# A change to a kernel

A Trainium2 kernel in raw Bass for eight cores. Each change is traced through the code before it is run; then its result is given, and at the end why.

## The inputs

From the reference program:

~~~python
D_MODEL = 1024
BATCH = 8
SEQ = 4096
DEPTH = 1
DEC_BATCH = 2
DEC_SEQ = 8192
GRID_W = 64
MIX_WIDTH = D_MODEL
ATTN_WIDTH = MIX_WIDTH // 2
FOURIER_WIDTH = MIX_WIDTH - ATTN_WIDTH
HEAD_DIM = 64
N_Q_HEADS = ATTN_WIDTH // HEAD_DIM
N_KV_HEADS = 2
GQA_GROUP = N_Q_HEADS // N_KV_HEADS
KV_WIDTH = N_KV_HEADS * HEAD_DIM
N_FOURIER_GROUPS = 4
FOURIER_GROUP_DIM = FOURIER_WIDTH // N_FOURIER_GROUPS
ROPE_THETA = 10000.0
Q_BLOCK = 128
EPS = 1e-6
SPLITS = [ATTN_WIDTH,
          ATTN_WIDTH + KV_WIDTH,
          ATTN_WIDTH + 2 * KV_WIDTH,
          2 * ATTN_WIDTH + 2 * KV_WIDTH,
          2 * ATTN_WIDTH + 2 * KV_WIDTH + FOURIER_WIDTH]
IN_WIDTH = 2 * ATTN_WIDTH + 2 * KV_WIDTH + 2 * FOURIER_WIDTH
def setup_inputs(seed: int = 0) -> dict:
    key = jax.random.key(seed)
    ks = jax.random.split(key, 10)
    f32 = jnp.float32
    x_prompt = jax.random.normal(ks[0], (BATCH, SEQ, D_MODEL), f32)
    x_sample = jax.random.normal(ks[1], (DEC_BATCH, DEC_SEQ, D_MODEL), f32)
    ln_w = 1.0 + 0.02 * jax.random.normal(ks[2], (DEPTH, D_MODEL), f32)
    w_in = jax.random.normal(ks[3], (DEPTH, D_MODEL, IN_WIDTH), f32) * D_MODEL ** -0.5
    q_norm = 1.0 + 0.02 * jax.random.normal(ks[4], (DEPTH, HEAD_DIM), f32)
    k_norm = 1.0 + 0.02 * jax.random.normal(ks[5], (DEPTH, HEAD_DIM), f32)
    w_fourier = jax.random.normal(ks[6], (DEPTH, N_FOURIER_GROUPS, FOURIER_GROUP_DIM, FOURIER_GROUP_DIM), f32) * FOURIER_GROUP_DIM ** -0.5
    b_fourier = 0.02 * jax.random.normal(ks[7], (DEPTH, N_FOURIER_GROUPS, FOURIER_GROUP_DIM), f32)
    w_out = jax.random.normal(ks[8], (DEPTH, MIX_WIDTH, D_MODEL), f32) * MIX_WIDTH ** -0.5
    final_norm = 1.0 + 0.02 * jax.random.normal(ks[9], (D_MODEL,), f32)
    return {"x_prompt": x_prompt, "x_sample": x_sample, "ln_w": ln_w, "w_in": w_in,
            "q_norm": q_norm, "k_norm": k_norm, "w_fourier": w_fourier, "b_fourier": b_fourier,
            "w_out": w_out, "final_norm": final_norm}
~~~

## The kernel

This version passes the check below. Parts that the changes do not touch are left out, as marked.

~~~python
import contextlib
import numpy as np
import ml_dtypes
import concourse.bass as bass
import concourse.mybir as mybir
from concourse.bass_utils import run_bass_kernel_spmd
F32 = mybir.dt.float32
BF16 = mybir.dt.bfloat16
AF = mybir.ActivationFunctionType
ALU = mybir.AluOpType
AX = mybir.AxisListType
bf = ml_dtypes.bfloat16
D = 1024
INW = 2304
EPS = 1e-6
N_CORES = 8
def rope_tab(tok):
    tok = np.asarray(tok)
    row = (tok // 64).astype(np.float32)
    col = (tok % 64).astype(np.float32)
    inv = (np.float32(10000.0) ** (-np.arange(0, 32, 2, dtype=np.float32) / np.float32(32))).astype(np.float32)
    ang = np.concatenate([row[..., None] * inv, col[..., None] * inv], axis=-1).astype(np.float32)
    return np.concatenate([np.cos(ang), np.sin(ang)], axis=-1).astype(np.float32)
def f1_mat():
    p = np.arange(128)[:, None]
    k = np.arange(128)[None, :]
    a = 2 * np.pi * p * k / 128.0
    return np.concatenate([np.cos(a), -np.sin(a)], axis=1) / np.sqrt(128.0)
def twiddle(J):
    S = 128 * J
    j = (np.arange(128) % J)[:, None]
    k1 = np.arange(128)[None, :]
    a = 2 * np.pi * j * k1 / S
    tr, ti = np.cos(a), -np.sin(a)
    return np.concatenate([tr, tr], 1).astype(np.float32), np.concatenate([ti, ti], 1).astype(np.float32)
# ... lines 36 to 52 left out
def cs_mats():
    c = np.arange(128)
    a = 2 * np.pi * np.outer(c, c) / 128.0
    return (np.cos(a) / np.sqrt(128.0)).astype(np.float32), (np.sin(a) / np.sqrt(128.0)).astype(np.float32)
class Job:
    def __init__(self, nm, S, J, own, tile0, pair0, unit0, chunk0, grp0, fch0, w1_0, w2_0):
        self.nm, self.S, self.J, self.own = nm, S, J, own
        self.r = 128 // J
        self.K2 = own // 128
        self.N2 = 2 * self.K2 * self.r
        self.NCH = own // 512
        self.NB = 128 // self.r
        self.PER2 = 512 // self.N2
        self.GRPS = self.NB // self.PER2
        self.tile0, self.pair0, self.unit0, self.chunk0 = tile0, pair0, unit0, chunk0
        self.grp0, self.fch0, self.w1_0, self.w2_0 = grp0, fch0, w1_0, w2_0
JS = Job("s", 8192, 64, 2048, 0, 0, 0, 0, 0, 0, 0, 0)
JP = Job("p", 4096, 32, 4096, 64, 32, 128, 4, 4 * JS.GRPS, 16, 16, 32)
JOBS = (JS, JP)
W2SEC = [(0, 512, 0, True), (768, 512, 512, True), (1792, 512, 1024, False)]
NSLOT = 6
def build():
    nc = bass.Bass("TRN2", target_bir_lowering=False)
    def din(name, shape, dt=F32):
        return nc.dram_tensor(name, list(shape), dt, kind="ExternalInput").ap()
# ... lines 78 to 96 left out
    yout = {"s": nc.dram_tensor("yo", [2048, D], F32, kind="ExternalOutput").ap(),
            "p": nc.dram_tensor("yp", [4096, D], F32, kind="ExternalOutput").ap()}
    ARENA_BYTES = 207 * 1024
    st = contextlib.ExitStack()
    arena = st.enter_context(nc.sbuf_tensor("arena", [128, ARENA_BYTES // 4], F32))
    psum = st.enter_context(nc.psum_tensor("psum", [128, 4096], F32))
    class Alloc:
        def __init__(self, base=0):
            self.off = base
# ... lines 106 to 120 left out
    def bank(i, n=1):
        return psum[:, 512 * i:512 * (i + n)]
    names = ("ident_ones ident consts_in vones qc_mm qc w1c sq ln rstd h tr hT proj u vx "
             "ksq kred kln krs kmul kxf kr ktr kT f1 p2 y2 f2 xg t3 x3 m3 fo w2c "
             "sqm ss2 ln2 rstd2 x2f tr2 bgf qmm q2 q3 q4 q5 q6 q7 qr qtr gmm gex ga1 ga2 yf "
             "qk ex pv oab rcc rcp rcg yT cmm radd csq css cln crs yo jobend").split()
    S = {n: st.enter_context(nc.semaphore(n)) for n in names}
    for n, k in (("w1in", 8), ("x_in", 3), ("rt_in", 2), ("tw_in", 1), ("w2in", NSLOT), ("x2_in", 2), ("rt2_in", 2), ("y_out", 2)):
        for i in range(k):
            S[n, i] = st.enter_context(nc.semaphore("%s%d" % (n, i)))
    A0 = Alloc(0)
    ident = A0.get((128,), BF16)
    f1 = A0.get((256,), BF16)
    lnw_col = A0.get((8,), F32)
# ... lines 135 to 143 left out
    def wk_set(A, N):
        return dict(xf=A.get((N,), F32), sq=A.get((N,), F32), ta=A.get((N // 2,), F32), tb=A.get((N // 2,), F32),
                    ssq=A.get((16,), F32), lnq=A.get((16,), F32), rsq=A.get((16,), F32))
    class Mem:
        pass
    def layout(job):
        m = Mem()
        AJ = Alloc(A0.off)
# ... lines 152 to 187 left out
        m.wkq = wk_set(A2, 512)
        m.qb = [A2.get((512,), BF16) for _ in range(2)]
        m.qT = [A2.get((4, 512), BF16) for _ in range(2)]
        m.sga = [A2.get((4, 512), BF16) for _ in range(2)]
# ... lines 192 to 203 left out
        m.y_nat = yout[job.nm].rearrange("(t p) c -> t p c", p=128)
        return m
    mem = {"s": layout(JS), "p": layout(JP)}
    slot_val = {}
    count = [0] * NSLOT
    for job in JOBS:
        for i in range(32):
            s = (job.w2_0 + i) % NSLOT
            count[s] += 32 if i < 4 else 16
            slot_val[job.nm, i] = count[s]
    use, xuse = {}, {}
    def uses_of(job, ch):
        c = job.chunk0 + ch
        prev = c - 1 if ch else None
        nxt = c + 1 if ch + 1 < job.NCH else None
        return c, prev, nxt
    def count_uses(c_out, c_in):
        for t in range(4):
            if c_in is not None:
                xuse["a", c_in, t] = len(xuse)
            if c_out is not None:
                xuse["c", c_out, t] = len(xuse)
        for t in range(5):
            if t < 4 and c_in is not None:
                use["tr", c_in, t] = len(use)
            if t < 4 and c_out is not None:
                use["c", c_out, t, 0] = len(use)
            if t < 4 and c_in is not None:
                use["q", c_in, t] = len(use)
            if t < 4 and c_out is not None:
                use["c", c_out, t, 1] = len(use)
            if t > 0 and c_in is not None:
                use["qt", c_in, t - 1] = len(use)
        if c_in is not None:
            for fc in range(8):
                use["g", c_in, fc] = len(use)
    for job in JOBS:
        count_uses(None, job.chunk0)
        for ch in range(job.NCH):
            c, prev, nxt = uses_of(job, ch)
            count_uses(prev, nxt)
        count_uses(job.chunk0 + job.NCH - 1, None)
    at_step = {}
    NSTEP0 = {"s": 0, "p": JS.NCH * 4 * JS.J}
    def bankb(n):
        return 6 + n % 2
    def pe(e):
        e.wait_ge(S["consts_in"], 160)
        for g in range(4):
            for ri, cst in enumerate((cc_t, sc_t)):
                e.matmul(bank(g * 2 + ri)[:, 0:128], cst, wf_t[:, g, :], start=True, stop=True).then_inc(S["qc_mm"], 1)
        e.wait_ge(S["qc"], 8)
        e.wait_ge(S["ident"], 1)
        for job in JOBS:
            pe_pass1(e, job)
            pe_fourier(e, job)
            pe_attention(e, job)
    def pe_pass1(e, job):
        m = mem[job.nm]
        def tr(T):
            hs, bt = T % 2, T % 2
            e.wait_ge(S["h"], T + 1)
            if T >= 2:
                e.wait_ge(S["hT"], T - 1)
            psT = bank(bt).bitcast(BF16)
            for kc in range(8):
                ins = e.transpose(psT[:, kc * 128:(kc + 1) * 128], m.hb[hs][:, kc * 128:(kc + 1) * 128], ident)
            ins.then_inc(S["tr"], 1)
        def ktr(K):
            e.wait_ge(S["kr"], 6 * (K + 1))
            if K >= 1:
                e.wait_ge(S["kT"], K)
            psK = bank(7).bitcast(BF16)
            for tl in range(2):
                ins = e.transpose(psK[:, tl * 128:(tl + 1) * 128], m.kb[K % 2][:, tl * 128:(tl + 1) * 128], ident)
            ins.then_inc(S["ktr"], 1)
        e.wait_ge(S["w1c"], job.w1_0 + 16)
        T0 = job.tile0
        tr(T0)
        for j in range(job.J):
            T, K = T0 + j, job.pair0 + j // 2
            if j + 1 < job.J:
                tr(T + 1)
            tl, bkv, bu, hs = j % 2, 2 + (j // 2) % 2, 4 + j % 3, T % 2
            e.wait_ge(S["hT"], T + 1)
# ... lines 289 to 294 left out
            for kc in range(8):
                e.matmul(bank(bkv)[:, tl * 256:(tl + 1) * 256], m.hT[hs][:, kc, :], m.w1[:, kc, 0:256], start=(kc == 0), stop=(kc == 7))
                ins = e.matmul(bank(bu), m.hT[hs][:, kc, :], m.w1[:, kc, 256:768], start=(kc == 0), stop=(kc == 7))
            ins.then_inc(S["proj"], 1)
            if tl == 1 and j >= 3:
                ktr(K - 1)
        ktr(job.pair0 + job.J // 2 - 1)
    def pe_fourier(e, job):
# ... lines 303 to 307 left out
        def stage1(n):
            F = job.unit0 + n
            g, bp, b1 = n // per_g, n % per_g, n % 3
            if n >= 3:
                e.wait_ge(S["p2"], F - 2)
            for bl in range(2):
                for cl in range(r):
                    cidx = g * 128 + (bp * 2 + bl) * r + cl
                    ins = e.matmul(bank(b1)[cl * J:(cl + 1) * J, bl * 256:(bl + 1) * 256], Uf[:, cidx:J * 512:512], f1,
                                   start=True, stop=True, tile_position=(0, cl * J))
            ins.then_inc(S["f1"], 1)
        def stage2(n):
            F = job.unit0 + n
            g, bp, s1 = n // per_g, n % per_g, n % 3
            e.wait_ge(S["y2"], 2 * (F + 1))
            for bl in range(2):
# ... lines 324 to 328 left out
                e.matmul(bank(b2)[:, pos * N2:(pos + 1) * N2], m.y2[s1][:, bl, 0, :], m.ga, start=True, stop=False)
                ins = e.matmul(bank(b2)[:, pos * N2:(pos + 1) * N2], m.y2[s1][:, bl, 1, :], m.gb, start=False, stop=True)
            ins.then_inc(S["f2"], 1)
        def stage3(g):
            e.wait_ge(S["xg"], 2 * (job.grp0 + (g + 1) * job.GRPS))
            for ch in range(job.NCH):
# ... lines 335 to 339 left out
                for t in range(4):
                    for ri in range(2):
                        ins = e.transpose(psT3[:, ri, t, :], m.xg[g % 2][:, ch * 4 + t, ri, :], ident)
                ins.then_inc(S["t3"], 1)
                e.wait_ge(S["x3"], n + 1)
                if n >= 2:
                    e.wait_ge(S["fo"], n - 1)
                for ri in range(2):
                    ins = e.matmul(bank(6 + s3), qc[:, g, ri, :], m.xT3[s3][:, ri, :], start=(ri == 0), stop=(ri == 1))
                ins.then_inc(S["m3"], 1)
        e.wait_ge(S["u"], job.tile0 + J)
        e.wait_ge(S["kT"], job.pair0 + J // 2)
        e.wait_ge(S["tw_in", 0], 64 * (1 if job is JS else 2))
        stage1(0)
        stage1(1)
        for n in range(total):
            if n + 2 < total:
                stage1(n + 2)
            stage2(n)
            if n % per_g == per_g - 1:
                stage3(n // per_g)
    def pe_attention(e, job):
        m = mem[job.nm]
        NKT = job.J
        now = [0]
        def free(n):
            if n >= 2:
                e.wait_ge(S["bgf"], n - 1)
        def background(c_out, c_in):
            if c_out is not None:
                cs = c_out % 2
                e.wait_ge(S["yT"], 4 * (c_out + 1))
                e.wait_ge(S["yf"], 4 * (c_out + 1))
            for t in range(5):
                if t < 4 and c_in is not None:
                    A = 4 * c_in + t
                    n = use["tr", c_in, t]
                    free(n)
                    e.wait_ge(S["x2f"], xuse["a", c_in, t] + 1)
                    psT = bank(bankb(n)).bitcast(BF16)
                    for kc in range(8):
                        ins = e.transpose(psT[:, kc * 128:(kc + 1) * 128], m.hb2[A % 2][:, kc * 128:(kc + 1) * 128], ident)
                    ins.then_inc(S["tr2"], 1)
                    at_step["tr", c_in, t] = now[0]
                    yield
                if t < 4 and c_out is not None:
                    n = use["c", c_out, t, 0]
                    free(n)
                    for c8 in range(8):
                        ins = e.matmul(bank(bankb(n)), m.yT[cs][:, c8, t * 128:(t + 1) * 128], m.wo[:, c8, 0:512], start=(c8 == 0), stop=(c8 == 7))
                        if c8 < 7:
                            yield
                    ins.then_inc(S["cmm"], 1)
                    at_step["c0", c_out, t] = now[0]
                    yield
                if t < 4 and c_in is not None:
                    n = use["q", c_in, t]
                    free(n)
                    e.wait_ge(S["bgf"], use["tr", c_in, t] + 1)
                    for kc in range(8):
                        ins = e.matmul(bank(bankb(n)), m.hTc[:, kc, t * 128:(t + 1) * 128], m.w2[:, kc, 0:512], start=(kc == 0), stop=(kc == 7))
                        if kc < 7:
                            yield
                    ins.then_inc(S["qmm"], 1)
                    at_step["q", c_in, t] = now[0]
                    yield
                if t < 4 and c_out is not None:
                    n = use["c", c_out, t, 1]
                    free(n)
                    for c8 in range(8):
                        ins = e.matmul(bank(bankb(n)), m.yT[cs][:, c8, t * 128:(t + 1) * 128], m.wo[:, c8, 512:1024], start=(c8 == 0), stop=(c8 == 7))
                        if c8 < 7:
                            yield
                    ins.then_inc(S["cmm"], 1)
                    at_step["c", c_out, t] = now[0]
                    yield
                if t > 0 and c_in is not None:
                    A = 4 * c_in + t - 1
                    n = use["qt", c_in, t - 1]
                    free(n)
                    e.wait_ge(S["qr"], 6 * (A + 1))
                    psQ = bank(bankb(n)).bitcast(BF16)
                    for hp in range(4):
                        ins = e.transpose(psQ[:, hp * 128:(hp + 1) * 128], m.qb[A % 2][:, hp * 128:(hp + 1) * 128], ident)
                    ins.then_inc(S["qtr"], 1)
                    at_step["qt", c_in, t - 1] = now[0]
                    yield
            if c_in is not None:
                e.wait_ge(S["bgf"], use["tr", c_in, 3] + 1)
                for fc in range(8):
                    n = use["g", c_in, fc]
                    free(n)
                    for kc in range(8):
                        ins = e.matmul(bank(bankb(n)), m.w2[:, kc, 512 + fc * 128:512 + (fc + 1) * 128], m.hTc[:, kc, :], start=(kc == 0), stop=(kc == 7))
                        if kc < 7:
                            yield
                    ins.then_inc(S["gmm"], 1)
                    at_step["g", c_in, fc] = now[0]
                    yield
        e.wait_ge(S["fo"], job.fch0 + 4 * job.NCH)
        e.wait_ge(S["w2c"], job.w2_0 + 32)
        now[0] = -1
        for _ in background(None, job.chunk0):
            pass
        for ch in range(job.NCH):
            c, prev, nxt = uses_of(job, ch)
            cs = c % 2
            i0 = NSTEP0[job.nm] + ch * 4 * NKT
            n_yield = (64 if prev is not None else 0) + (4 + 32 + 4 + 64 if nxt is not None else 0)
            rate = n_yield / (4 * (NKT - 8))
            bg = background(prev, nxt)
            def qk(i, hp, kt):
                sb = 2 * (i % 2)
                if i >= 2:
                    e.wait_ge(S["ex"], i - 1)
                e.matmul(bank(sb), m.kT[0:64, kt * 128:(kt + 1) * 128], m.qT[cs][0:64, hp, :], start=True, stop=True)
                e.matmul(bank(sb + 1), m.kT[64:128, kt * 128:(kt + 1) * 128], m.qT[cs][64:128, hp, :], start=True, stop=True).then_inc(S["qk"], 1)
            e.wait_ge(S["bgf"], use["qt", c, 3] + 1)
            qk(i0, 0, 0)
            qk(i0 + 1, 0, 1)
            owed = 0.0
            for k in range(4 * NKT):
                i, hp, kt = i0 + k, k // NKT, k % NKT
                now[0] = k
                if k + 2 < 4 * NKT:
                    qk(i + 2, (k + 2) // NKT, (k + 2) % NKT)
                H = 4 * c + hp
# ... lines 467 to 476 left out
            for _ in bg:
                pass
        now[0] = -1
        for _ in background(job.chunk0 + job.NCH - 1, None):
            pass
    def act(e):
        for job in JOBS:
            act_pass1(e, job)
            act_fourier(e, job)
            act_attention(e, job)
    def act_pass1(e, job):
        m = mem[job.nm]
        T0, J = job.tile0, job.J
        def stat(T):
            hs, xs = T % 2, T % 3
            ss, lnv, rstd = m.st_s[hs][:, 0:1], m.st_s[hs][:, 1:2], m.st_s[hs][:, 2:3]
            e.wait_ge(S["x_in", xs], 16 * (T // 3 + 1))
            e.activation(m.junk, m.xt[xs], AF.Square, accum_out=ss).then_inc(S["sq"], 1)
            e.wait_ge(S["sq"], T + 1)
            e.activation(lnv, ss, AF.Ln, bias=epsc, scale=1.0 / D).then_inc(S["ln"], 1)
            e.wait_ge(S["ln"], T + 1)
            if T >= 2:
                e.wait_ge(S["h"], T - 1)
            e.activation(rstd, lnv, AF.Exp, scale=-0.5).then_inc(S["rstd"], 1)
        def krstd(K):
            wk = m.wkk[K % 2]
            e.wait_ge(S["kred"], K + 1)
            e.activation(wk["lnq"][:, 0:4], wk["ssq"][:, 0:4], AF.Ln, bias=epsc, scale=1.0 / 64).then_inc(S["kln"], 1)
            e.wait_ge(S["kln"], K + 1)
            e.activation(wk["rsq"][:, 0:4], wk["lnq"][:, 0:4], AF.Exp, scale=-0.5).then_inc(S["krs"], 1)
        if job is JS:
            e.wait_ge(S["ident"], 2)
        stat(T0)
        stat(T0 + 1)
        e.wait_ge(S["vones"], 1 if job is JS else 2)
        for j in range(J):
            T, K, tl, bkv, bu = T0 + j, job.pair0 + j // 2, j % 2, 2 + (j // 2) % 2, 4 + j % 3
# ... lines 514 to 527 left out
    def act_fourier(e, job):
        m = mem[job.nm]
        per_g = job.NB // 2
        for g in range(4):
            xs = g % 2
            for gr in range(job.GRPS):
                grp = g * job.GRPS + gr
                b2, cb0 = 3 + grp % 2, gr * job.PER2
                last = g * per_g + (cb0 + job.PER2 - 1) // 2
                e.wait_ge(S["f2"], job.unit0 + last + 1)
                for ri in range(2):
                    src = bank(b2).rearrange("p (b ri k c) -> p b ri k c", b=job.PER2, ri=2, k=job.K2)[:, :, ri, :, :]
# ... lines 540 to 550 left out
    def act_attention(e, job):
        m = mem[job.nm]
        NKT = job.J
        def tile_in(c, t):
            A = 4 * c + t
            st2 = m.st2[xuse["a", c, t] % 4]
            e.wait_ge(S["ss2"], A + 1)
            e.activation(st2[:, 1:2], st2[:, 0:1], AF.Ln, bias=epsc, scale=1.0 / D).then_inc(S["ln2"], 1)
            e.wait_ge(S["ln2"], A + 1)
            e.activation(st2[:, 2:3], st2[:, 1:2], AF.Exp, scale=-0.5).then_inc(S["rstd2"], 1)
        def q_norm_(c, t):
            A = 4 * c + t
            wk = m.wkq
            e.wait_ge(S["q3"], A + 1)
            e.activation(wk["lnq"][:, 0:8], wk["ssq"][:, 0:8], AF.Ln, bias=epsc, scale=1.0 / 64).then_inc(S["q4"], 1)
            e.wait_ge(S["q4"], A + 1)
            e.activation(wk["rsq"][:, 0:8], wk["lnq"][:, 0:8], AF.Exp, scale=-0.5).then_inc(S["q5"], 1)
        def gate(c, fc):
            n = use["g", c, fc]
            e.wait_ge(S["gmm"], 8 * c + fc + 1)
            if 8 * c + fc >= 1:
                e.wait_ge(S["bgf"], use["g", *((c, fc - 1) if fc else (c - 1, 7))] + 1)
            e.activation(m.eg, bank(bankb(n)), AF.Exp, scale=-1.0).then_inc(S["gex"], 1)
        def tile_out(c, t):
            Y = 4 * c + t
            st2 = m.st2[xuse["c", c, t] % 4]
            e.wait_ge(S["css"], Y + 1)
            e.activation(st2[:, 1:2], st2[:, 0:1], AF.Ln, bias=epsc, scale=1.0 / D).then_inc(S["cln"], 1)
            e.wait_ge(S["cln"], Y + 1)
            e.activation(st2[:, 2:3], st2[:, 1:2], AF.Exp, scale=-0.5).then_inc(S["crs"], 1)
        c0 = job.chunk0
        for t in range(4):
            tile_in(c0, t)
            q_norm_(c0, t)
        for fc in range(8):
            gate(c0, fc)
        for ch in range(job.NCH):
            c, prev, nxt = uses_of(job, ch)
            i0 = NSTEP0[job.nm] + ch * 4 * NKT
            left, step = [], 0
            def place(key, lag, kind, cc, t):
                last = (at_step[key, cc, t] // NKT + 1) * NKT - 1
                left.append((max(step, min(at_step[key, cc, t] + lag, last)), kind, cc, t))
                return left[-1][0]
            for t in range(5):
                if t < 4 and nxt is not None:
                    step = place("tr", 0, 0, nxt, t)
                if t > 0 and prev is not None:
                    step = place("c", 5, 3, prev, t - 1)
                if t < 4 and nxt is not None:
                    after = at_step["tr", nxt, t + 1] if t < 3 else at_step["qt", nxt, t]
                    lag = min(4, after + 1 - at_step["q", nxt, t])
                    step = place("q", lag, 1, nxt, t)
            if nxt is not None:
                for fc in range(8):
                    step = place("g", 1, 2, nxt, fc)
            for k in range(4 * NKT):
                i = i0 + k
                e.wait_ge(S["qk"], i + 1)
                if i >= 3:
                    e.wait_ge(S["pv"], i - 2)
                sb = 2 * (i % 2)
                e.activation(m.pT[i % 3], bank(sb, 2), AF.Exp, scale=0.125).then_inc(S["ex"], 1)
                while left and (left[0][0] <= k or k == 4 * NKT - 1):
                    _, kind, cc, t = left.pop(0)
                    (tile_in, q_norm_, gate, tile_out)[kind](cc, t)
        for t in range(4):
            tile_out(c0 + job.NCH - 1, t)
    def dve(e):
        for g in range(4):
            for ri in range(2):
                e.wait_ge(S["qc_mm"], g * 2 + ri + 1)
                e.tensor_copy(qc[:, g, ri, :], bank(g * 2 + ri)[:, 0:128]).then_inc(S["qc"], 1)
        for job in JOBS:
            dve_pass1(e, job)
            dve_fourier(e, job)
            dve_attention(e, job)
    def convert(e, dst, kc, sec, stage):
        c0, n, d0, perm = sec
        if perm:
            o = dst[:, kc, d0:d0 + n].rearrange("p (hp ab d) -> p hp ab d", hp=4, ab=2)
            i = stage[:, 0:n].rearrange("p (ab hp d) -> p hp ab d", hp=4, ab=2)
        else:
            o, i = dst[:, kc, d0:d0 + n], stage[:, 0:n]
        return e.tensor_scalar(o, i, lnw_col[:, kc:kc + 1], None, ALU.mult)
    def dve_pass1(e, job):
# ... lines 637 to 641 left out
        for i in range(16):
            slot = i % 8
            e.wait_ge(S["w1in", slot], 16 * ((job.w1_0 + i) // 8 + 1))
            sec = (512, 256, 0, False) if i % 2 == 0 else (1280, 512, 256, False)
            convert(e, m.w1, i // 2, sec, m.stage[slot]).then_inc(S["w1c"], 1)
        def h(T):
            hs, xs = T % 2, T % 3
            e.wait_ge(S["rstd"], T + 1)
            if T >= 2:
                e.wait_ge(S["tr"], T - 1)
            e.tensor_scalar(m.hb[hs], m.xt[xs], m.st_s[hs][:, 2:3], None, ALU.mult).then_inc(S["h"], 1)
        def hT(T):
            hs, bt = T % 2, T % 2
            e.wait_ge(S["tr"], T + 1)
            if T >= 2:
                e.wait_ge(S["proj"], T - 1)
            e.tensor_copy(m.hT[hs].rearrange("p a b -> p (a b)"), bank(bt).bitcast(BF16)).then_inc(S["hT"], 1)
# ... lines 659 to 672 left out
        def kT(K):
            e.wait_ge(S["ktr"], K + 1)
            e.tensor_copy(m.kT[:, (K - K0) * 256:(K - K0 + 1) * 256], bank(7).bitcast(BF16)[:, 0:256]).then_inc(S["kT"], 1)
# ... lines 676 to 678 left out
        for j in range(J):
            T, K = T0 + j, K0 + j // 2
# ... lines 681 to 690 left out
    def dve_fourier(e, job):
        m = mem[job.nm]
        for n in range(2 * job.NB):
            F, s1 = job.unit0 + n, n % 3
            pv = bank(s1).rearrange("p (b c) -> p b c", b=2)
            e.wait_ge(S["f1"], F + 1)
            if n >= 3:
                e.wait_ge(S["y2"], 2 * (F - 2))
            e.tensor_tensor(m.p12[s1][:, 0, :, :], pv, m.t1.unsqueeze(1).to_broadcast([128, 2, 256]), ALU.mult)
            e.tensor_tensor(m.p12[s1][:, 1, :, :], pv, m.t2.unsqueeze(1).to_broadcast([128, 2, 256]), ALU.mult).then_inc(S["p2"], 1)
    def dve_attention(e, job):
        m = mem[job.nm]
        NKT = job.J
        e.wait_ge(S["fo"], job.fch0 + 4 * job.NCH)
        for i in range(32):
# ... lines 706 to 708 left out
            if i < 8:
                e.tensor_copy(m.wo[:, i, :], m.stage2[slot]).then_inc(S["w2c"], 1)
            else:
                convert(e, m.w2, (i - 8) // 3, W2SEC[(i - 8) % 3], m.stage2[slot]).then_inc(S["w2c"], 1)
        def tile_h(c, t):
            A, X = 4 * c + t, xuse["a", c, t]
            st2, xt = m.st2[X % 4], m.xt2[X % 2]
            e.wait_ge(S["x2_in", X % 2], 16 * (X // 2 + 1))
            outs = sum(1 for k, x in xuse.items() if k[0] == "c" and x < X)
            if outs:
                e.wait_ge(S["css"], outs)
            e.tensor_tensor(m.junk2, xt, xt, ALU.mult).then_inc(S["sqm"], 1)
            e.wait_ge(S["sqm"], A + 1)
            e.tensor_reduce(st2[:, 0:1], m.junk2, AX.X, ALU.add).then_inc(S["ss2"], 1)
            e.wait_ge(S["rstd2"], A + 1)
            if A >= 2:
                e.wait_ge(S["tr2"], A - 1)
            e.tensor_scalar(m.hb2[A % 2], xt, st2[:, 2:3], None, ALU.mult).then_inc(S["x2f"], 1)
        def tile_hT(c, t):
            n = use["tr", c, t]
            e.wait_ge(S["tr2"], 4 * c + t + 1)
            if t == 0 and c != job.chunk0:
                e.wait_ge(S["gmm"], 8 * c)
            e.tensor_copy(m.hTc[:, :, t * 128:(t + 1) * 128], bank(bankb(n)).bitcast(BF16).rearrange("p (a b) -> p a b", a=8)).then_inc(S["bgf"], 1)
        def tile_q(c, t):
            A, n, wk = 4 * c + t, use["q", c, t], m.wkq
            xf, sq, ssq, rsq = wk["xf"], wk["sq"], wk["ssq"][:, 0:8], wk["rsq"][:, 0:8]
            e.wait_ge(S["qmm"], A + 1)
            if A >= 1:
                e.wait_ge(S["qr"], 6 * A)
            e.tensor_copy(xf, bank(bankb(n))).then_inc(S["bgf"], 1)
            e.wait_ge(S["bgf"], n + 1)
            e.tensor_tensor(sq, xf, xf, ALU.mult).then_inc(S["q2"], 1)
# ... lines 742 to 747 left out
            e.tensor_tensor(xf.rearrange("p (h d) -> p h d", d=64), sq.rearrange("p (h d) -> p h d", d=64),
                            gq.unsqueeze(1).to_broadcast([128, 8, 64]), ALU.mult).then_inc(S["q7"], 1)
        def tile_qT(c, t):
            A, n = 4 * c + t, use["qt", c, t]
            e.wait_ge(S["qtr"], A + 1)
            if t == 0 and c - job.chunk0 >= 2:
                e.wait_ge(S["qk"], NSTEP0[job.nm] + (c - 1 - job.chunk0) * 4 * NKT)
            e.tensor_copy(m.qT[c % 2][:, :, t * 128:(t + 1) * 128],
                          bank(bankb(n)).bitcast(BF16)[:, 0:512].rearrange("p (h k) -> p h k", h=4)).then_inc(S["bgf"], 1)
        def gate(c, fc):
            G, n, cs = 8 * c + fc, use["g", c, fc], c % 2
            e.wait_ge(S["gex"], G + 1)
            e.tensor_scalar(m.eg, m.eg, 1.0, None, ALU.add).then_inc(S["ga1"], 1)
            e.wait_ge(S["ga1"], G + 1)
            e.reciprocal(m.eg, m.eg).then_inc(S["ga2"], 1)
            e.wait_ge(S["ga2"], G + 1)
            if fc == 4 and c >= 2:
                e.wait_ge(S["yf"], 4 * (c - 1))
            dst = m.sga[cs][:, fc, :] if fc < 4 else m.sgf[cs][:, fc - 4, :]
            if fc == 0 and c >= 2:
                e.wait_ge(S["yT"], 4 * (c - 1))
            e.tensor_tensor(dst, bank(bankb(n)), m.eg, ALU.mult).then_inc(S["bgf"], 1)
        def tile_out_add(c, t, half):
            Y, X, n = 4 * c + t, xuse["c", c, t], use["c", c, t, half]
            if half == 0:
                e.wait_ge(S["x2_in", X % 2], 16 * (X // 2 + 1))
                if Y >= 2:
                    e.wait_ge(S["y_out", Y % 2], 16 * (Y // 2))
            e.wait_ge(S["cmm"], 2 * Y + half + 1)
            e.tensor_tensor(m.rr[Y % 2][:, half * 512:(half + 1) * 512], bank(bankb(n)),
                            m.xt2[X % 2][:, half * 512:(half + 1) * 512], ALU.add).then_inc(S["bgf"], 1)
        def tile_out_stat(c, t):
            Y, X = 4 * c + t, xuse["c", c, t]
            e.wait_ge(S["bgf"], use["c", c, t, 1] + 1)
            e.tensor_tensor(m.junk2, m.rr[Y % 2], m.rr[Y % 2], ALU.mult).then_inc(S["x2f"], 1)
            e.wait_ge(S["x2f"], X + 1)
            e.tensor_reduce(m.st2[X % 4][:, 0:1], m.junk2, AX.X, ALU.add).then_inc(S["css"], 1)
        def tile_out_scale(c, t):
            Y, X = 4 * c + t, xuse["c", c, t]
            e.wait_ge(S["crs"], Y + 1)
            e.scalar_tensor_tensor(m.rr[Y % 2], m.rr[Y % 2], m.st2[X % 4][:, 2:3], fn_bc, ALU.mult, ALU.mult).then_inc(S["yo"], 1)
        def background(c_out, c_in):
            for t in range(5):
                if t < 4 and c_in is not None:
                    yield at_step["tr", c_in, t]
                    tile_h(c_in, t)
                    tile_hT(c_in, t)
                if 0 < t < 4 and c_out is not None:
                    tile_out_scale(c_out, t - 1)
                if t < 4 and c_out is not None:
                    yield at_step["c0", c_out, t]
                    tile_out_add(c_out, t, 0)
                if t < 4 and c_in is not None:
                    yield at_step["q", c_in, t]
                    tile_q(c_in, t)
                if t < 4 and c_out is not None:
                    yield at_step["c", c_out, t]
                    tile_out_add(c_out, t, 1)
                    tile_out_stat(c_out, t)
                if t > 0 and c_in is not None:
                    yield at_step["qt", c_in, t - 1]
                    tile_qT(c_in, t - 1)
                if t == 4 and c_out is not None:
                    tile_out_scale(c_out, 3)
            if c_in is not None:
                for fc in range(8):
                    yield at_step["g", c_in, fc]
                    gate(c_in, fc)
        def finalize(c, hp):
            H, cs = 4 * c + hp, c % 2
            oab, rc = m.oab, m.rc
            e.wait_ge(S["pv"], NSTEP0[job.nm] + (c - job.chunk0) * 4 * NKT + (hp + 1) * NKT)
            e.tensor_copy(oab[:, 0, :], bank(4)).then_inc(S["oab"], 1)
            e.tensor_copy(oab[:, 1, :], bank(5)).then_inc(S["oab"], 1)
            e.wait_ge(S["oab"], 2 * H + 2)
            e.tensor_copy(rc[0:64, :], oab[64:128, 0, :]).then_inc(S["rcc"], 1)
            e.tensor_copy(rc[64:128, :], oab[0:64, 1, :]).then_inc(S["rcc"], 1)
            e.wait_ge(S["rcc"], 2 * H + 2)
            e.reciprocal(rc, rc).then_inc(S["rcp"], 1)
        def finalize2(c, hp):
            H, cs = 4 * c + hp, c % 2
            oab, rc = m.oab, m.rc
            e.wait_ge(S["rcg"], H + 1)
            if hp == 0 and c - job.chunk0 >= 2:
                e.wait_ge(S["cmm"], 8 * (c - 1))
            e.tensor_tensor(m.yT[cs][0:64, hp, :], oab[0:64, 0, :], rc[0:64, :], ALU.mult)
            e.tensor_tensor(m.yT[cs][64:128, hp, :], oab[64:128, 1, :], rc[64:128, :], ALU.mult).then_inc(S["yT"], 1)
        for _ in background(None, job.chunk0):
            pass
        for ch in range(job.NCH):
            c, prev, nxt = uses_of(job, ch)
            bg = background(prev, nxt)
            due = next(bg, None)
            for hp in range(4):
                while due is not None and due < (hp + 1) * NKT:
                    due = next(bg, None)
                finalize(c, hp)
                if due is not None and due < (hp + 2) * NKT:
                    due = next(bg, None)
                finalize2(c, hp)
            assert due is None
        for _ in background(job.chunk0 + job.NCH - 1, None):
# ... lines 850 to 852 left out
    def pool(e):
        e.memset(ident, 1.0).then_inc(S["ident_ones"], 1)
        e.wait_ge(S["ident_ones"], 1)
        e.affine_select(ident, ident, [[-1, 128]], ALU.is_equal, 0.0, base=0, channel_multiplier=1).then_inc(S["ident"], 1)
        e.memset(epsc, EPS).then_inc(S["ident"], 1)
        e.dma_start(out=f1, in_=f1_d).then_inc(S["consts_in"], 16)
        e.dma_start(out=lnw_col, in_=ln_w.rearrange("(k p) -> p k", p=128), allow_slow_non_contiguous=True).then_inc(S["consts_in"], 16)
# ... lines 860 to 871 left out
    def rope(e, name, first, xf, ta, tb, out, tab, heads):
        t = len(tab)
        x4 = xf.rearrange("p (t h i two) -> p t h i two", t=t, h=heads, two=2)
        o4 = out.rearrange("p (t h i two) -> p t h i two", t=t, h=heads, two=2)
# ... lines 876 to 889 left out
    def load_w1(e, job, parity):
        m = mem[job.nm]
        for i in range(16):
            if i % 2 != parity:
                continue
            slot, kc = i % 8, i // 2
            if i >= 8:
                e.wait_ge(S["w1c"], job.w1_0 + i - 7)
            c0, n = (512, 256) if i % 2 == 0 else (1280, 512)
            e.dma_start(out=m.stage[slot][:, 0:n], in_=w_in[kc * 128:(kc + 1) * 128, c0:c0 + n]).then_inc(S["w1in", slot], 16)
    def load_w2(e, job, parity):
        m = mem[job.nm]
        for i in range(32):
# ... lines 903 to 913 left out
            else:
                kc, (c0, n, _, _) = (i - 8) // 3, W2SEC[(i - 8) % 3]
                e.dma_start(out=m.stage2[slot][:, 0:n], in_=w_in[kc * 128:(kc + 1) * 128, c0:c0 + n]).then_inc(S["w2in", slot], 16)
    def pool_pass1(e, job):
        m = mem[job.nm]
# ... lines 919 to 925 left out
        def load_rt(K):
            jp = K - job.pair0
            e.dma_start(out=m.rt[K % 2], in_=rk[nm][2 * jp:2 * jp + 2].rearrange("t p c -> p t c")).then_inc(S["rt_in", K % 2], 16)
# ... lines 929 to 931 left out
        for jp in range(KN):
            K = K0 + jp
# ... lines 934 to 942 left out
    def pool_fourier(e, job):
        m = mem[job.nm]
        for n in range(2 * job.NB):
            F, s1 = job.unit0 + n, n % 3
            e.wait_ge(S["p2"], F + 1)
            if n >= 3:
                e.wait_ge(S["f2"], F - 2)
            p = m.p12[s1]
            e.tensor_tensor(m.y2[s1][:, :, 0, :], p[:, 0, :, 0:128], p[:, 1, :, 128:256], ALU.subtract).then_inc(S["y2"], 1)
            e.tensor_tensor(m.y2[s1][:, :, 1, :], p[:, 1, :, 0:128], p[:, 0, :, 128:256], ALU.add).then_inc(S["y2"], 1)
    def pool_attention(e, job):
# ... lines 954 to 957 left out
        def load_rt2(A):
            e.dma_start(out=m.rt2[A % 2], in_=rq[nm][A - 4 * job.chunk0]).then_inc(S["rt2_in", A % 2], 16)
        def tile_q(c, t):
            A, wk = 4 * c + t, m.wkq
            e.wait_ge(S["q7"], A + 1)
            e.wait_ge(S["rt2_in", A % 2], 16 * (A // 2 + 1))
            if A >= 2:
                e.wait_ge(S["qtr"], A - 1)
            rope(e, "qr", 6 * A, wk["xf"], wk["ta"], wk["tb"], m.qb[A % 2], [(0, m.rt2[A % 2].unsqueeze(1))], 8)
            if A + 2 < 4 * (job.chunk0 + job.NCH):
                e.wait_ge(S["qr"], 6 * (A + 1))
                load_rt2(A + 2)
        def gate(c, k):
            cs, ch = c % 2, c - job.chunk0
            e.wait_ge(S["bgf"], use["g", c, 4 + k] + 1)
            if k == 0 and ch >= 2:
                e.wait_ge(S["cmm"], 8 * (c - 1))
            e.tensor_tensor(m.yT[cs][:, 4 + k, :], m.foT[:, k, ch * 512:(ch + 1) * 512], m.sgf[cs][:, k, :], ALU.mult).then_inc(S["yf"], 1)
        def finalize(c, hp):
            H = 4 * c + hp
            e.wait_ge(S["rcp"], H + 1)
            e.tensor_tensor(m.rc, m.rc, m.sga[c % 2][:, hp, :], ALU.mult).then_inc(S["rcg"], 1)
        def background(c_in):
            if c_in is not None:
                for t in range(4):
                    yield at_step["q", c_in, t]
                    tile_q(c_in, t)
                for k in range(4):
                    yield at_step["g", c_in, 4 + k]
                    gate(c_in, k)
        load_rt2(4 * job.chunk0)
        load_rt2(4 * job.chunk0 + 1)
        e.wait_ge(S["w2c"], job.w2_0 + 32)
        for _ in background(job.chunk0):
            pass
        for ch in range(job.NCH):
            c, prev, nxt = uses_of(job, ch)
            bg = background(nxt)
            due = next(bg, None)
            for hp in range(4):
                while due is not None and due < (hp + 1) * NKT:
                    due = next(bg, None)
                finalize(c, hp)
            assert due is None
    def sp(e):
        for job in JOBS:
# ... lines 1004 to 1010 left out
            for j in range(job.J):
                T = job.tile0 + j
                if j >= 3:
                    e.wait_ge(S["h"], T - 2)
                e.dma_start(out=m.xt[T % 3], in_=m.x_str[j]).then_inc(S["x_in", T % 3], 16)
            e.wait_ge(S["fo"], job.fch0 + 4 * job.NCH)
            load_w2(e, job, 0)
            def load_x(key):
                X = xuse[key]
                if X >= 2:
                    e.wait_ge(S["x2f"], X - 1)
                e.dma_start(out=m.xt2[X % 2], in_=m.x_nat[4 * (key[1] - job.chunk0) + key[2]]).then_inc(S["x2_in", X % 2], 16)
            def store(c, t):
                Y = 4 * c + t
                e.wait_ge(S["yo"], Y + 1)
                e.dma_start(out=m.y_nat[Y - 4 * job.chunk0], in_=m.rr[Y % 2]).then_inc(S["y_out", Y % 2], 16)
            for t in range(4):
                load_x(("a", job.chunk0, t))
            for ch in range(job.NCH):
                c, prev, nxt = uses_of(job, ch)
                for t in range(4):
                    if nxt is not None:
                        load_x(("a", nxt, t))
                    if prev is not None:
                        load_x(("c", prev, t))
                        if t:
                            store(prev, t - 1)
                if prev is not None:
                    store(prev, 3)
            last = job.chunk0 + job.NCH - 1
            for t in range(4):
                load_x(("c", last, t))
                if t:
                    store(last, t - 1)
            store(last, 3)
        e.wait_ge(S["y_out", 0], 16 * 24)
        e.wait_ge(S["y_out", 1], 16 * 24)
    block = st.enter_context(nc.Block())
    block.tensor(pe)
    block.scalar(act)
    block.vector(dve)
# ... lines 1052 to 1055 left out
_NC = None
_CONST = None
def _consts():
# ... lines 1059 to 1065 left out
    c["rq_p"] = np.stack([rope_tab(128 * k2 + p) for k2 in range(32)]).astype(np.float32)
    c["rq_s"] = [np.stack([rope_tab(2048 * qr + 128 * k2 + p) for k2 in range(16)]).astype(np.float32) for qr in range(4)]
    c["f1"] = f1_mat().astype(np.float32).astype(bf)
    c["t1_s"], c["t2_s"] = twiddle(64)
    c["t1_p"], c["t2_p"] = twiddle(32)
    gs = [g_mats(64, list(range(16 * qr, 16 * qr + 16))) for qr in range(4)]
    c["ga_s"] = [g[0].astype(np.float32).astype(bf) for g in gs]
    c["gb_s"] = [g[1].astype(np.float32).astype(bf) for g in gs]
    gp = g_mats(32, list(range(32)))
    c["ga_p"] = gp[0].astype(np.float32).astype(bf)
    c["gb_p"] = gp[1].astype(np.float32).astype(bf)
    c["cc"], c["sc"] = cs_mats()
    _CONST = c
    return c
def kernel(x_prompt, x_sample, ln_w, w_in, q_norm, k_norm, w_fourier, b_fourier, w_out, final_norm):
    global _NC
    if _NC is None:
        _NC = build()
# ... lines 1084 to 1088 left out
    shared = {
# ... lines 1090 to 1098 left out
        "t1_s": c["t1_s"], "t2_s": c["t2_s"], "t1_p": c["t1_p"], "t2_p": c["t2_p"],
        "ga_p": c["ga_p"], "gb_p": c["gb_p"], "cc": c["cc"], "sc": c["sc"],
    }
    in_maps = []
    for core in range(N_CORES):
        b, qr = core // 4, core % 4
        m = dict(shared)
        m["xp"] = np.ascontiguousarray(x_prompt[core])
        m["xs"] = np.ascontiguousarray(x_sample[b])
        m["xo"] = np.ascontiguousarray(x_sample[b, 2048 * qr:2048 * (qr + 1)])
        m["rq_s"] = c["rq_s"][qr]
        m["ga_s"] = c["ga_s"][qr]
        m["gb_s"] = c["gb_s"][qr]
        in_maps.append(m)
    res = run_bass_kernel_spmd(nc, in_maps, core_ids=list(range(N_CORES)))
    y_prompt = np.stack([np.asarray(res.results[core]["yp"], f32) for core in range(N_CORES)])
    y_sample = np.empty((2, 8192, D), f32)
    for core in range(N_CORES):
        b, qr = core // 4, core % 4
        y_sample[b, 2048 * qr:2048 * (qr + 1)] = np.asarray(res.results[core]["yo"], f32)
    return (y_prompt, y_sample)
~~~

## The check

Each version is built for the chip and then run in the instruction-level simulator with its race detector on. The run must end, and the outputs must be finite and agree with the reference within bounds. A version can fail by a data race, a semaphore race, a deadlock, NaN or inf, wrong values, a read of memory that it has not written, or a refusal by the build. The simulator fills memory that was never written with NaN and refuses most reads of bytes that still belong to an earlier tile.

## Change 1, to the kernel above

~~~diff
--- before.py
+++ after.py
@@ -219,8 +219,10 @@
         return c, prev, nxt
     def count_uses(c_out, c_in):
         for t in range(4):
-            if c_in is not None:
-                xuse["a", c_in, t] = len(xuse)
+            if c_in is not None and t == 0:
+                xuse["a", c_in, 0] = len(xuse)
+            if c_in is not None and t < 3:
+                xuse["a", c_in, t + 1] = len(xuse)
             if c_out is not None:
                 xuse["c", c_out, t] = len(xuse)
         for t in range(5):
@@ -232,11 +234,13 @@
                 use["q", c_in, t] = len(use)
             if t < 4 and c_out is not None:
                 use["c", c_out, t, 1] = len(use)
-            if t > 0 and c_in is not None:
+            if 0 < t < 4 and c_in is not None:
                 use["qt", c_in, t - 1] = len(use)
         if c_in is not None:
             for fc in range(8):
                 use["g", c_in, fc] = len(use)
+                if fc == 3:
+                    use["qt", c_in, 3] = len(use)
     for job in JOBS:
         count_uses(None, job.chunk0)
         for ch in range(job.NCH):
@@ -365,6 +369,15 @@
         def free(n):
             if n >= 2:
                 e.wait_ge(S["bgf"], n - 1)
+        def qtr(c, t):
+            A, n = 4 * c + t, use["qt", c, t]
+            free(n)
+            e.wait_ge(S["qr"], 6 * (A + 1))
+            psQ = bank(bankb(n)).bitcast(BF16)
+            for hp in range(4):
+                ins = e.transpose(psQ[:, hp * 128:(hp + 1) * 128], m.qb[A % 2][:, hp * 128:(hp + 1) * 128], ident)
+            ins.then_inc(S["qtr"], 1)
+            at_step["qt", c, t] = now[0]
         def background(c_out, c_in):
             if c_out is not None:
                 cs = c_out % 2
@@ -413,16 +426,8 @@
                     ins.then_inc(S["cmm"], 1)
                     at_step["c", c_out, t] = now[0]
                     yield
-                if t > 0 and c_in is not None:
-                    A = 4 * c_in + t - 1
-                    n = use["qt", c_in, t - 1]
-                    free(n)
-                    e.wait_ge(S["qr"], 6 * (A + 1))
-                    psQ = bank(bankb(n)).bitcast(BF16)
-                    for hp in range(4):
-                        ins = e.transpose(psQ[:, hp * 128:(hp + 1) * 128], m.qb[A % 2][:, hp * 128:(hp + 1) * 128], ident)
-                    ins.then_inc(S["qtr"], 1)
-                    at_step["qt", c_in, t - 1] = now[0]
+                if 0 < t < 4 and c_in is not None:
+                    qtr(c_in, t - 1)
                     yield
             if c_in is not None:
                 e.wait_ge(S["bgf"], use["tr", c_in, 3] + 1)
@@ -435,7 +440,11 @@
                             yield
                     ins.then_inc(S["gmm"], 1)
                     at_step["g", c_in, fc] = now[0]
-                    yield
+                    for _ in range(5):
+                        yield
+                    if fc == 3:
+                        qtr(c_in, 3)
+                        yield
         e.wait_ge(S["fo"], job.fch0 + 4 * job.NCH)
         e.wait_ge(S["w2c"], job.w2_0 + 32)
         now[0] = -1
@@ -445,7 +454,7 @@
             c, prev, nxt = uses_of(job, ch)
             cs = c % 2
             i0 = NSTEP0[job.nm] + ch * 4 * NKT
-            n_yield = (64 if prev is not None else 0) + (4 + 32 + 4 + 64 if nxt is not None else 0)
+            n_yield = (64 if prev is not None else 0) + (4 + 32 + 4 + 96 if nxt is not None else 0)
             rate = n_yield / (4 * (NKT - 8))
             bg = background(prev, nxt)
             def qk(i, hp, kt):
@@ -579,8 +588,10 @@
             e.wait_ge(S["cln"], Y + 1)
             e.activation(st2[:, 2:3], st2[:, 1:2], AF.Exp, scale=-0.5).then_inc(S["crs"], 1)
         c0 = job.chunk0
+        tile_in(c0, 0)
         for t in range(4):
-            tile_in(c0, t)
+            if t < 3:
+                tile_in(c0, t + 1)
             q_norm_(c0, t)
         for fc in range(8):
             gate(c0, fc)
@@ -588,19 +599,19 @@
             c, prev, nxt = uses_of(job, ch)
             i0 = NSTEP0[job.nm] + ch * 4 * NKT
             left, step = [], 0
-            def place(key, lag, kind, cc, t):
+            def place(key, lag, kind, cc, t, more=0):
                 last = (at_step[key, cc, t] // NKT + 1) * NKT - 1
-                left.append((max(step, min(at_step[key, cc, t] + lag, last)), kind, cc, t))
+                left.append((max(step, min(at_step[key, cc, t] + lag, last)), kind, cc, t + more))
                 return left[-1][0]
+            if nxt is not None:
+                step = place("tr", -2, 0, nxt, 0)
             for t in range(5):
-                if t < 4 and nxt is not None:
-                    step = place("tr", 0, 0, nxt, t)
+                if t < 3 and nxt is not None:
+                    step = place("tr", 3, 0, nxt, t, 1)
                 if t > 0 and prev is not None:
                     step = place("c", 5, 3, prev, t - 1)
                 if t < 4 and nxt is not None:
-                    after = at_step["tr", nxt, t + 1] if t < 3 else at_step["qt", nxt, t]
-                    lag = min(4, after + 1 - at_step["q", nxt, t])
-                    step = place("q", lag, 1, nxt, t)
+                    step = place("q", 4, 1, nxt, t)
             if nxt is not None:
                 for fc in range(8):
                     step = place("g", 1, 2, nxt, fc)
@@ -790,8 +801,11 @@
             for t in range(5):
                 if t < 4 and c_in is not None:
                     yield at_step["tr", c_in, t]
-                    tile_h(c_in, t)
+                    if t == 0:
+                        tile_h(c_in, 0)
                     tile_hT(c_in, t)
+                    if t < 3:
+                        tile_h(c_in, t + 1)
                 if 0 < t < 4 and c_out is not None:
                     tile_out_scale(c_out, t - 1)
                 if t < 4 and c_out is not None:
@@ -804,7 +818,7 @@
                     yield at_step["c", c_out, t]
                     tile_out_add(c_out, t, 1)
                     tile_out_stat(c_out, t)
-                if t > 0 and c_in is not None:
+                if 0 < t < 4 and c_in is not None:
                     yield at_step["qt", c_in, t - 1]
                     tile_qT(c_in, t - 1)
                 if t == 4 and c_out is not None:
@@ -813,6 +827,9 @@
                 for fc in range(8):
                     yield at_step["g", c_in, fc]
                     gate(c_in, fc)
+                    if fc == 3:
+                        yield at_step["qt", c_in, 3]
+                        tile_qT(c_in, 3)
         def finalize(c, hp):
             H, cs = 4 * c + hp, c % 2
             oab, rc = m.oab, m.rc
@@ -1028,9 +1045,11 @@
                 load_x(("a", job.chunk0, t))
             for ch in range(job.NCH):
                 c, prev, nxt = uses_of(job, ch)
+                if nxt is not None:
+                    load_x(("a", nxt, 0))
                 for t in range(4):
-                    if nxt is not None:
-                        load_x(("a", nxt, t))
+                    if nxt is not None and t < 3:
+                        load_x(("a", nxt, t + 1))
                     if prev is not None:
                         load_x(("c", prev, t))
                         if t:
~~~

### Trace

1. The hunks in order:
- `count_uses`, `xuse`: order with both chunks becomes a0, a1, c0, a2, c1, a3, c2, c3 (slots of `xt2`, `st2`, counts of `x2f`).
- `count_uses`, `use`: `qt` of t=3 moves after gate 3 (banks 6/7, `bgf` counts).
- PE: `qtr` helper; `qt` only for 0<t<4 inside the loop; five idle yields after each gate; `qtr(c_in, 3)` after gate 3; `n_yield` gains 32.
- ACT: the prologue runs `tile_in` one tile ahead; `place` gets `more`; `tile_in` t+1 at `tr`(t)+3, tile 0 at `tr`(0)-2; `q_norm_` always at lag 4.
- DVE: `tile_h(t+1)` after `tile_hT(t)`; `tile_qT(3)` after gate 3.
- SP: loads follow the new `xuse` order.

2. Do the `x2f` counts match? Steady DVE order: `tile_h` 0, `tile_h` 1, stat 0, `tile_h` 2, stat 1, `tile_h` 3, stat 2, stat 3. SP issues a0, a1, c0, a2, c1, a3, c2, c3. Both equal the new `xuse`. With X based at 8: a2 is X=11, and its load waits `x2f` >= 10, so a1 (X=9, same slot) has been consumed. c0 (X=10) waits for 9, so a0 has been consumed. The slots close.

3. Does SP block itself? At t=1 it issues a2, then c1 (needs stat 0), then store 0 (needs scale 0). DVE reaches scale 0 after `tile_h(2)`, whose load is already issued. `tile_out_add` of Y+2 waits for store Y, which SP issues before it needs anything from Y+2. No cycle.

4. `st2[X % 4]`: c3 (X=15) now shares a slot with the next a2 (X=19), a new pairing. ACT writes column 2 for X=19 while scale of Y=3 read it. SP's `store(prev, 3)` waits on `yo` before it issues any next-chunk load, and `tile_h(2)` waits on `x2_in` for X=19. That chain orders the two. The pair c1 (12) and next a0 (16) is ordered by the same store. `junk2` is guarded by `css` through `outs`, by `rstd2`, which follows the reduce, and between stat 2 and stat 3 by the `crs` wait of scale 2.

5. Moved `qt` 3: PE uses run g3 = n, qt3 = n+1, g4 = n+2. DVE runs gate 3, `tile_qT(3)`, gate 4, the same order, so `bgf` counts agree. `free` gives a two-bank rotation. ACT gate 4 waits `use["g", c, 3] + 1`, and g3 precedes qt3, so `eg` stays guarded. The chunk opening waits `use["qt", c, 3] + 1`, which covers all of `qT`.

6. Yield total: gates 8*(7+5)=96, `tr` 4, `q` 32, `qt` 4: 136 without c_out, 200 with. This equals the new `n_yield`. Rates: job s 136/224=0.607 and 200/224=0.893; job p 136/96=1.417 and 200/96=2.083.

7. Prologue: ACT runs in0, in1, q0, in2, q1, in3, q2, q3. DVE runs h0, hT0, h1, q0, hT1, h2, q1, qT0 and onward. The waits fall in the same order, and PE's `tr`(1) needs only `x2f` of `tile_h(1)`. This closes.

8. How far can ACT run while PE sits in background work at step p? PE sets `now[0] = k`, then issues `qk(i + 2)`. So `qk` has been issued through p+2, and `e.wait_ge(S["qk"], i + 1)` lets ACT finish step p+2 and no more. Any ACT item that PE transitively needs at step p must be placed at p+2 or earlier.

9. `tile_in(t+1)` at `tr`(t)+3: PE needs it at `tr`(t+1). That is 10 calls later without c_out (about 7 steps in job p; 9 calls at t=0), 25 or 26 with it (12 steps). Steps fit. The end-of-segment clamp only makes it earlier.

10. `q_norm_` at `q`(t)+4: what does PE need from DVE before that? `tile_q` copies the bank (`bgf`), then multiplies, and its result needs `rsq`, which ACT's `q5` delivers. The wait itself is in left-out lines, but `rsq` is unpacked for that use and `q5` has that single producer. DVE therefore holds inside `tile_q(t)` until ACT reaches step `q`(t)+4. Behind it on the DVE queue stands `tile_hT(t+1)`.

11. PE at t+1: `tr`(t+1) can issue, since `tile_h(t+1)` now precedes `tile_q(t)`. Next, the first call of `q`(t+1) does `e.wait_ge(S["bgf"], use["tr", c_in, t] + 1)` for tile t+1. It needs `tile_hT(t+1)`, hence `tile_q(t)` finished, hence ACT past `q`(t)+4. The requirement is start of `q`(t+1) >= `q`(t)+2.

12. The old line `lag = min(4, after + 1 - at_step["q", nxt, t])` held `q_norm_` to at most `tr`(t+1)+1, always within PE's reach. The diff removes that bound.

13. Calls for c_out absent: `tr`0 is call 1; `q`0 takes calls 2 to 9, recorded in call 9; no `qt` follows at t=0; `tr`1 is call 10; `q`1 starts in call 11. Job s: two calls take 3.3 steps, safe. With c_out, eight c-matmuls lie between: DVE-dependent c1 half 0 starts ten calls later, 4.8 steps at 2.083, safe. For t>=1 without c_out, the gap is three calls, 2.1 steps at 1.417, so at least 2: just safe.

14. Job p, ch=0, t=0: two calls at 1.417 per step are 1.41 steps, so the gap may be 1 or 2. The loop that spends `owed` is in the left-out lines of `pe_attention`. What is printed is `owed = 0.0` and `rate`. If each eligible step adds `rate` and takes a call for each whole unit: eligible step 6 totals 8.5 (call 8), step 7 totals 9.92 (call 9), step 8 totals 11.33 (calls 10 and 11). So `q`0 is at some k, and `tr`1 and `q`1's start both at k+1.

15. Then ACT's `q_norm_(c, 0)` stands after exp k+4 (far from the segment end at 31, so no clamp helps). PE in step k+1 has issued `qk` through k+3 and waits on `bgf` for hT 1. DVE waits on `q5`. ACT waits for `qk` of k+4. The three wait on each other. With a spending rule that rounds the other way (a call taken while any `owed` remains), calls 9 and 11 fall at 6 and 8 and the run gets through; the printed names favour whole units.

16. Weighing: counts, slots, banks and yields agree. The fault is the unbounded lag of 4 in the first chunk of job p, where `tile_hT(1)` still queues behind `tile_q(0)`. It does not depend on timing, only on the spending rule. Forecast: the second job's first attention chunk stops for ever, a deadlock; job s would come through before it.

Verdict before the run: it deadlocks (chance of passing: 17 in 100).

### Result

The version deadlocked.

~~~text
DeadlockException: Deadlock detected!
simulate(): machine quiescent with 5 timeline(s) still parked — deadlock:
  Core 0: DVE waits for ACT, ACT waits for PE, PE waits for DVE.
  Core 0: DVE is stuck at I-33129 (EventSemaphore, just before kernel.py:756): q5 (Sem146) is 20 and must be >= 21. ACT I-26521 (Activation, kernel.py:576) would add 1, but comes 6 instructions after I-26515, where ACT is stuck; 27 more instructions would add to it.
  Core 0: ACT is stuck at I-26515 (EventSemaphore, just before kernel.py:624): qk (Sem156) is 1038 and must be >= 1039. PE I-13378 (Matmult, kernel.py:465) would add 1, but comes 4 instructions after I-13374, where PE is stuck; 1009 more instructions would add to it.
  Core 0: PE is stuck at I-13374 (EventSemaphore, just before kernel.py:413): bgf (Sem141) is 134 and must be >= 135. DVE I-33134 (TensorCopy, kernel.py:743) would add 1, but comes 5 instructions after I-33129, where DVE is stuck; 201 more instructions would add to it.
  Core 0: PL is stuck at I-36749 (EventSemaphore, just before kernel.py:898): q7 (Sem148) is 20 and must be >= 21. DVE I-33132 (TensorTensor, kernel.py:759) would add 1, but comes 3 instructions after I-33129, where DVE is stuck; 27 more instructions would add to it.
  Core 0: SP is stuck at I-37653 (EventSemaphore, just before kernel.py:1039): x2f (Sem139) is 38 and must be >= 39. DVE I-33142 (TensorScalarPtr, kernel.py:737) would add 1, but comes 13 instructions after I-33129, where DVE is stuck; 57 more instructions would add to it.
~~~

## Trying a fix

Steps 11 to 15 found this. `q5` must reach 21, so A=20 (chunk 5, tile 0). `qk` 1038 covers steps through k=13; ACT waits at k=14, with `q_norm_` behind that exp. PE at k=11 lacks `bgf` 135, `tile_hT(1)`. Only `q_norm_`'s lag needs its old bound back.

~~~diff
--- before.py
+++ after.py
@@ -612,5 +612,6 @@
                     step = place("c", 5, 3, prev, t - 1)
                 if t < 4 and nxt is not None:
-                    step = place("q", 4, 1, nxt, t)
+                    lag = min(4, at_step["tr", nxt, t + 1] + 1 - at_step["q", nxt, t]) if t < 3 else 4
+                    step = place("q", lag, 1, nxt, t)
             if nxt is not None:
                 for fc in range(8):
~~~

For t<3 `q_norm_` now stands no later than `tr`(t+1)+1, and PE in that step has issued `qk` one step further still. The earlier `tile_in` at `tr`(t)+3 does not push it back. For t=3 the lag of 4 is safe: without c_out the next dependence is gate 1, at least ten calls away; with c_out the next head starts before gate 0 and PE's `oab` wait there comes first, but `q_norm_` at `q`(3)+4 stands before it. Counts and banks are unchanged, and job s already got through. The remaining risk is a fault hidden in the later chunks of job p. Chance of passing: 90 in 100.

The patched version passed the check.

The run confirms that the restored bound cures the hang: each `q_norm_` for t < 3 stands within the steps PE has issued. It gives up part of the longer lag in chunks without c_out; the one-tile lead of `tile_in` and the moved `qt` stay. The pass does not show that `4` at t = 3 is the largest safe lag, and the patched version was not run on a chip.

## Why change 1 failed

An ACT item that PE needs, directly or through other engines, at step p must stand at p+2 or earlier. The rule comes from `qk(i + 2)` in PE's loop and the `qk` wait before each exp. Before the change, `lag = min(4, after + 1 - at_step["q", nxt, t])` kept `q_norm_` within that limit. Queues in program order and semaphore waits would hang a chip equally.

The trace in hindsight. The forecast before the first run was right. Steps 10, 11 and 14 decided it.

Step 7 is false at "needs only `x2f` of `tile_h(1)`": `free(n)` also waits for `bgf` from `tile_hT(0)`, harmless since that precedes `tile_h(1)` on DVE.

Step 9 is false, with c_out, at "PE needs it at `tr`(t+1)": `free` before c half 1 waits for the half-0 add, behind `tile_h(t+1)` on DVE, 17 calls or about 8 steps after `tr`(t); its conclusion stands.

Step 11 is false, with c_out and t >= 1, at "`tr`(t+1) can issue": `free` there waits for the half-1 add of t, which stands behind `tile_q(t)` on DVE. That call comes ten calls or 4.8 steps after `q`(t), so it is safe, and the step holds for the chunk without c_out that hung.

Step 14 rested on a guess about the left-out `owed` loop. The failing run settles it: `q`0 at step 10, `q`1's start at step 11. Step 16's claim that job s comes through is confirmed by the stop in chunk 5, which belongs to job p.

To carry over. When a placement lag on one queue loses its bound, compute for each chunk and yield rate, the first chunk without a preceding output above all, whether the item still falls within the steps another engine has issued before that engine needs the result.
